# A change to a kernel

A Trainium2 kernel in Tile. Each change is traced through the code before it is run; then its result is given, and at the end why.

## The inputs

From the reference program:

~~~python
D_MODEL = 1024
BATCH = 1
SEQ = 512
DEPTH = 2
CTX_LEN = 256
GRID_W = 64
N_DIR = 2
MIX_W = 512
N_BRANCH = 3
HG_HEADS = 4
HG_DK = 128
HG_DV = MIX_W // HG_HEADS
ML_HEADS = 4
ML_DV = MIX_W // ML_HEADS
ML_DQK = ML_DV // 2
LRU_W = MIX_W
LRU_BLOCKS = 8
LRU_BD = LRU_W // LRU_BLOCKS
LRU_C = 8.0
CONV_W = 4
CONV_LEFT = 2
FFN_HIDDEN = ((8 * D_MODEL // 3 + 255) // 256) * 256
CHUNK = 64
EPS = 1e-6
NEG_BIG = -1e30
LB_TINY = 1e-30
IN_SIZES = (
    HG_HEADS * HG_DK,
    HG_HEADS * HG_DV,
    HG_HEADS * HG_DV,
    N_DIR * HG_HEADS * HG_DK,
    ML_HEADS * ML_DQK,
    ML_HEADS * ML_DQK,
    ML_HEADS * ML_DV,
    ML_HEADS * ML_DV,
    N_DIR * ML_HEADS,
    N_DIR * ML_HEADS,
    LRU_W,
    LRU_W,
    N_BRANCH * D_MODEL,
)
N_IN = sum(IN_SIZES)
ML_FGATE_IDX = 9
N_MIX_PARTS = 12
kernel_name = 'hybrid_hgrn2_mlstm_rglru_dit_trunk'
~~~

The reference program's inputs, by name, type and shape:

~~~text
x: float32 [1, 512, 1024]
c: float32 [1, 1024]
ctx: float32 [1, 256, 1024]
c_ctx: float32 [1024]
w_ada: float32 [2, 1024, 6144]
b_ada: float32 [2, 6144]
ln1: float32 [2, 1024]
w_in: float32 [2, 1024, 8208]
b_in: float32 [2, 8208]
hg_lb_raw: float32 [2, 2, 512]
hg_norm: float32 [2, 512]
ml_norm: float32 [2, 512]
conv_w: float32 [2, 4, 512]
conv_b: float32 [2, 512]
lru_gate_w: float32 [2, 2, 2, 8, 64, 64]
lru_gate_b: float32 [2, 2, 2, 512]
lru_lambda: float32 [2, 2, 512]
w_branch: float32 [2, 3, 512, 1024]
w_out: float32 [2, 1024, 1024]
ln2: float32 [2, 1024]
w_ffn_in: float32 [2, 1024, 5632]
w_ffn_out: float32 [2, 2816, 1024]
final_norm: float32 [1024]
~~~

## The kernel

This version passes the check below. Parts that the changes do not touch are left out, as marked.

~~~python
from contextlib import ExitStack
from itertools import chain
import concourse.bass as bass
import concourse.tile as tile
from concourse import mybir
from concourse._compat import with_exitstack
F32 = mybir.dt.float32
F32R = mybir.dt.float32r
I32 = mybir.dt.int32
U8 = mybir.dt.uint8
AF = mybir.ActivationFunctionType
OP = mybir.AluOpType
AX = mybir.AxisListType
D = 1024
NK = 8
CTX = 256
LAT = 512
T = CTX + LAT
NCH = 6
GW = 64
GR = 8
FFN = 2816
HID_PARTS = ((0, 8), (8, 8), (16, 6))
EPS = 1e-6
LRU_C = 8.0
GELU_C = 0.7978845608028654
O_Q, O_V, O_G, O_F = 0, 512, 1024, 1536
O_MQ, O_MK, O_MV, O_MO = 2560, 2816, 3072, 3584
O_IG, O_LX, O_LY, O_GATE = 4096, 4112, 4624, 5136
ORD = ((0, 1, 2, 3, 4, 5), (1, 0, 5, 4, 3, 2))
LEVELS = (1, 2, 4, 8, 16, 32, 64)
BUFS = {
    "q": 2, "F": 4, "K": 4, "Q": 3, "ks": 3, "kt": 2, "sd": 2, "o": 2, "th": 2, "z": 1, "v": 6,
    "bh": 8, "hid": 16, "gt": 2, "ny": 4, "tok": 6, "aw": 11, "jk": 1, "zs": 4, "adar": 2, "lt": 2, "xn": 8,
}
M_ORDER = (("v", 516), ("z", T), ("o", T), ("kt", T), ("ks", 384), ("F", T), ("sd", T), ("th", T), ("q", T), ("K", T), ("Q", T))
HOIST = 4000
@with_exitstack
def trunk_kernel(ctx: ExitStack, tc: tile.TileContext, a: dict, out: bass.AP):
    nc = tc.nc
    PSUM = bass.MemoryType.PSUM
    const = ctx.enter_context(tc.tile_pool(name="const", bufs=1))
    hp = ctx.enter_context(tc.tile_pool(name="hp", bufs=16))
    wp = ctx.enter_context(tc.tile_pool(name="wp", bufs=2))
    sm = ctx.enter_context(tc.tile_pool(name="sm", bufs=4))
    pp = ctx.enter_context(tc.tile_pool(name="pp", bufs=4, space=PSUM))
    dr = ctx.enter_context(tc.tile_pool(name="dr", bufs=1, space=bass.MemoryType.DRAM))
    n_names = [0]
    hoist = [0]
    part = [""]
    def nm(p):
        n_names[0] += 1
        return f"{part[0]}{p}{n_names[0]}"
    pool = [None]
    def S(tag, n=T, dt=F32, p=128):
        return pool[0].tile([p, n], dt, tag=tag, name=nm(tag), bufs=BUFS[tag])
    def phase(name, order=()):
        st = ExitStack()
        pool[0] = st.enter_context(tc.tile_pool(name=name, bufs=1, reuse_waits="tile"))
        for tag, n in order:
            S(tag, n)
        return st
    def H():
        return hp.tile([128, T], F32R, tag="h", name=nm("h"))
    def small(n, tag, p=128, dt=F32, bufs=4):
        return sm.tile([p, n], dt, tag=tag, name=nm(tag), bufs=bufs)
    def acc(dt=F32):
        return pp.tile([128, 512], dt, tag="acc", name=nm("acc"))
    def mx(dt=F32):
        return pp.tile([128, 512], dt, tag="mx", name=nm("mx"), bufs=2)
    def pl(dt=F32):
        return pp.tile([128, 512], dt, tag="pl", name=nm("pl"), bufs=2)
    def dram(shape):
        n = nm("d")
        return dr.tile(shape, F32, tag=n, name=n)
    def raw(ap, off, dims):
        return bass.AP(tensor=ap.tensor, offset=ap.offset + off, ap=[ap.ap[0]] + [list(d) for d in dims])
    V, ACT, G, PE = nc.vector, nc.scalar, nc.gpsimd, nc.tensor
    def ld(o, i):
        nc.sync.dma_start(o, i)
    ii = const.tile([128, 128], I32, name="ii")
    jj = const.tile([128, 128], I32, name="jj")
    G.iota(ii, pattern=[[0, 128]], base=0, channel_multiplier=1)
    G.iota(jj, pattern=[[1, 128]], base=0, channel_multiplier=0)
    ident = const.tile([128, 128], F32, name="ident")
    V.tensor_tensor(ident, ii, jj, op=OP.is_equal)
    ones = const.tile([128, 1], F32, name="ones")
    V.memset(ones, 1.0)
    crow = const.tile([16, 128], F32, name="crow")
    ld(crow[0:8], a["c"].rearrange("b (k p) -> (b k) p", p=128))
# ... lines 91 to 93 left out
    def tok_load(j0, j1):
        for j in range(j0, j1):
            t = S("tok", D)
            ld(t, a["ctx"][0, j * 128:(j + 1) * 128] if j < 2 else a["x"][0, (j - 2) * 128:(j - 1) * 128])
            tokst.append(t)
    def ada_src(l, s, j):
        return a["w_ada"][l][s * 256:(s + 1) * 256, j * 512:(j + 1) * 512].rearrange("(k p) c -> p k c", p=128)
    def aw_load(j):
        awt[j] = []
        for s in range(4):
            w = S("aw", 1024).rearrange("p (k c) -> p k c", k=2)
            ld(w, ada_src(0, s, j))
            awt[j].append(w)
    def rows(ap):
        return ap.rearrange("(r p) -> r p", p=128)
    vec = [{}, {}]
    negb, halfb = [None, None], [None, None]
    vtiles = []
    for l in range(2):
        specs = [
            [("b_ada", rows(a["b_ada"][l]), 48), ("ln1", rows(a["ln1"][l]), 8)],
            [("ln2", rows(a["ln2"][l]), 8), ("conv_w", a["conv_w"][l].rearrange("j (t p) -> (j t) p", p=128), 16),
             ("conv_b", rows(a["conv_b"][l]), 4),
# ... lines 117 to 123 left out
        for i, sp_ in enumerate(specs):
            n = sum(s[2] for s in sp_)
            vt_ = const.tile([128, n], F32, name=f"vec{l}{i}")
            vtiles.append((sp_, vt_, n))
            r = 0
            for name, src, k in sp_:
                vec[l][name] = vt_[:, r:r + k]
                r += k
    def vec_dma(i):
        sp_, vt_, n = vtiles[i]
        st = small(128, "vst", bufs=2)
        r = 0
        for name, src, k in sp_:
            ld(st[r:r + k], src)
            r += k
        return st
    def vec_load(i, st=None):
        _, vt_, n = vtiles[i]
        st = st or vec_dma(i)
        ps = pl()
        PE.transpose(ps[:, :n], st[:n], ident[:n, :n])
        V.tensor_copy(vt_, ps[:, :n])
    ps = pl()
    PE.transpose(ps[:, :16], crow, ident[:16, :16])
    csb = const.tile([128, 16], F32, name="csb")
    V.tensor_copy(csb, ps[:, :16])
    csg = const.tile([128, 16], F32, name="csg")
    ACT.activation(csg, csb, AF.Sigmoid)
    V.tensor_tensor(csg, csg, csb, op=OP.mult)
    csk = const.tile([128, 8, 2], F32, name="csk")
# ... lines 154 to 160 left out
    extra = [const.tile([128, T], F32, name=f"extra{i}") for i in range(2)]
    mod = [const.tile([128, 48, 2], F32, name=f"mod{l}") for l in range(2)]
    def split_w(w, n, wh, wl):
        ACT.activation(wh[:, :n], w[:, :n], AF.Copy)
        V.tensor_tensor(wl[:, :n], w[:, :n], wh[:, :n].bitcast(F32), op=OP.subtract)
    WN = 1088
    def wtiles():
        w = wp.tile([128, WN], F32, tag="w", name=nm("w"), bufs=2)
        wh = wp.tile([128, WN], F32R, tag="wh", name=nm("wh"), bufs=3)
        wl = wp.tile([128, WN], F32R, tag="wl", name=nm("wl"), bufs=3)
        return w, wh, wl
    def wload(src, r0, nk, c0, ncol, extra=None):
        with tc.high_priority(hoist[0]):
            w, wh, wl = wtiles()
            cw = ncol + (extra[1] if extra else 0)
            n = nk * cw
            v = w[:, :n].rearrange("p (k c) -> p k c", k=nk)
            ld(v[:, :, :ncol], src[r0:r0 + nk * 128, c0:c0 + ncol].rearrange("(k p) c -> p k c", p=128))
            if extra:
                ld(v[:, :, ncol:], src[r0:r0 + nk * 128, extra[0]:extra[0] + extra[1]].rearrange("(k p) c -> p k c", p=128))
            split_w(w, n, wh, wl)
        return (wh[:, :n].rearrange("p (k c) -> p k c", k=nk), wl[:, :n].rearrange("p (k c) -> p k c", k=nk))
    def ada_bias(l, j, p2):
        b = vec[l]["b_ada"][:, 4 * j:4 * j + 4]
        V.tensor_tensor(mod[l][:, 4 * j:4 * j + 4, :], p2, b[:, :, None].to_broadcast([128, 4, 2]), op=OP.add)
    def ada_pe(j):
        ps = pl()
        for s in range(4):
            w = awt[j][s]
            for k in range(2):
                kk = 2 * s + k
                PE.matmul(ps[0:2, :], csk[:, kk, :], w[:, k, :], start=kk == 0, stop=kk == 7)
        with tc.high_priority(HOIST):
            rw = S("adar", 512, p=2)
            V.tensor_copy(rw, ps[0:2, :])
            p2 = pl()
            for i in range(4):
                PE.transpose(p2[:, 2 * i:2 * i + 2], rw[:, i * 128:(i + 1) * 128], ident[0:2, 0:2])
            ada_bias(0, j, p2[:, 0:8].rearrange("p (i s) -> p i s", s=2))
    def ada_acc(ac, kk, wv):
        for i in range(2):
            if kk == 0:
                V.tensor_scalar(ac[i], wv, csk[:, kk, i:i + 1], None, op0=OP.mult)
            else:
                V.scalar_tensor_tensor(ac[i], wv, csk[:, kk, i:i + 1], ac[i], op0=OP.mult, op1=OP.add)
    def ada_reduce(l, j, ac):
        p2 = pl()
        for i in range(4):
            for k in range(2):
                PE.matmul(p2[:, 2 * i + k:2 * i + k + 1], ac[k][:, i * 128:(i + 1) * 128], ones, start=True, stop=True)
        ada_bias(l, j, p2[:, 0:8].rearrange("p (i s) -> p i s", s=2))
    def ada_steps(l, js):
        for j in js:
            ac = None
            for s in range(4):
                was, part[0] = part[0], f"ada{l}_{j}_"
                w = wp.tile([128, WN], F32, tag="w", name=nm("w"), bufs=2)
                wv = w[:, :1024].rearrange("p (k c) -> p k c", k=2)
                with tc.high_priority(HOIST):
                    ld(wv, ada_src(l, s, j))
                if s == 0:
                    ac = [S("ny", 512), S("ny", 512)]
                for k in range(2):
                    ada_acc(ac, 2 * s + k, wv[:, k, :])
                if s == 3:
                    ada_reduce(l, j, ac)
                part[0] = was
                yield
    nsc = [[const.tile([128, 8, 2], F32, name=f"nsc{l}{i}") for i in range(2)] for l in range(2)]
    def norm_scale(l, i, m0, m1):
        part = (1, 4)[i]
        lnv = vec[l][("ln1", "ln2")[i]]
        V.scalar_tensor_tensor(nsc[l][i][:, m0:m1], mod[l][:, part * 8 + m0:part * 8 + m1, :], 1.0,
                               lnv[:, m0:m1, None].to_broadcast([128, m1 - m0, 2]), op0=OP.add, op1=OP.mult)
    def rsqrt(o, x, shape, scale, eps, tag):
        n = 1
        for k in shape:
            n *= k
        def small(_, tg, dt=F32):
            t = sm.tile([128, n], dt, tag=tg, name=nm(tg))
            return t.rearrange("p (h c) -> p h c", h=shape[0]) if len(shape) > 1 else t
        h = small(n, tag + "h")
        V.tensor_scalar(h, x, scale, eps, op0=OP.mult, op1=OP.add)
        ti = small(n, tag + "i", dt=I32)
        V.tensor_scalar(ti, h.bitcast(I32), 1, None, op0=OP.logical_shift_right)
        V.tensor_scalar(ti, ti, -1, 0x5F3759DF, op0=OP.mult, op1=OP.add)
        y = ti.bitcast(F32)
        for it in range(3):
            t = small(n, tag + "t")
            V.tensor_tensor(t, y, y, op=OP.mult)
            V.scalar_tensor_tensor(t, t, -0.5, h, op0=OP.mult, op1=OP.mult)
            y2 = o if it == 2 else small(n, tag + "y")
            V.scalar_tensor_tensor(y2, t, 1.5, y, op0=OP.add, op1=OP.mult)
            y = y2
    def log1p_exp_neg_abs(o, x, n, tag):
        e = small(n, tag + "e", bufs=1)
        ACT.activation(e, x, AF.Abs)
        ACT.activation(e, e, AF.Exp, scale=-1.0)
        t = small(n, tag + "u", bufs=1)
        V.tensor_scalar(t, e, 2.0, None, op0=OP.add)
        V.reciprocal(t, t)
        V.tensor_tensor(e, e, t, op=OP.mult)
        y2 = small(n, tag + "v", bufs=1)
        V.tensor_tensor(y2, e, e, op=OP.mult)
# ... lines 265 to 268 left out
        V.scalar_tensor_tensor(p, p, 1.0, e, op0=OP.add, op1=OP.mult)
        V.tensor_scalar(o, p, 2.0, None, op0=OP.mult)
    class Stat:
        def __init__(self, n, w):
            self.n, self.w, self.sq = n, w, None
        def add(self, x):
            with tc.high_priority(HOIST):
                t = S("gt", self.w)[:, :self.n]
                ACT.activation(t, x, AF.Square)
                if self.sq is None:
                    self.sq = t
                else:
                    V.tensor_tensor(self.sq, self.sq, t, op=OP.add)
        def bcast(self):
            nch = self.n // 128
            ps = mx()
            for c in range(nch):
                PE.matmul(ps[:, c:c + 1], self.sq[:, c * 128:(c + 1) * 128], ones, start=True, stop=True)
            rs = small(nch, "nrs")
            rsqrt(rs, ps[:, :nch], (nch,), 1.0 / D, EPS, "nr")
            pb = mx()
            for c in range(nch):
                PE.transpose(pb[:, c * 128:(c + 1) * 128], rs[:, c:c + 1].to_broadcast([128, 128]), ident)
            return pb
    def norm_mod(l, i, xs, st, segs, hv):
        n = st.n
        with tc.high_priority(HOIST):
            pb = st.bcast()
        shift = (0, 3)[i]
        for m in range(NK):
            y = S("ny", 512)[:, :n]
            for o0, o1, s, view in segs:
                hi, lo = hv(m, o0, o1)
                sh = mod[l][:, shift * 8 + m, s:s + 1]
                yv = y[:, o0:o1]
                V.scalar_tensor_tensor(yv, xs[m][:, o0:o1], nsc[l][i][:, m, s:s + 1], pb[:, o0:o1], op0=OP.mult, op1=OP.mult)
                if view:
                    yv = view(yv)
                ACT.activation(hi, yv, AF.Identity, bias=sh)
                V.scalar_tensor_tensor(lo, yv, sh, hi.bitcast(F32), op0=OP.add, op1=OP.subtract)
    def dense(w, ah, al, groups, nk=NK, ao=0):
        wh, wl = w
        for off, n in groups:
            ps = acc()
            i = 0
            for k in range(nk):
                for A, B in ((wh, ah), (wh, al), (wl, ah)):
                    PE.matmul(ps[:, :n], A[:, k, :], B[k][:, off - ao:off - ao + n], start=(i == 0), stop=(i == 3 * nk - 1))
                    i += 1
            yield ps[:, :n], off, n
    ALL = ((0, 512), (512, 256))
    HG3 = ((0, 384), (384, 384))
    LATG = ((256, 512),)
    xsp = [dram([128, T]) for m in range(NK)]
    sp8, nsp8 = [], []
    lb = const.tile([128, 2, 8], F32, name="lb")
    oml = const.tile([128, 2, 8], F32, name="oml")
    lbm = const.tile([128, 2, 8], F32, name="lbm")
    def late_consts():
        for i in range(1, len(vtiles)):
            vec_load(i)
        for l in range(2):
            nb = const.tile([128, 32], F32, name=f"negb{l}")
            V.tensor_scalar(nb, vec[l]["b_lo"], -1.0, None, op0=OP.mult)
            negb[l] = nb
            hb = const.tile([128, 64], F32, name=f"halfb{l}")
            V.tensor_scalar(hb[:, :32], vec[l]["b_lo"], 0.5, None, op0=OP.mult)
            V.tensor_scalar(hb[:, 32:], vec[l]["b_hi"], 0.5, None, op0=OP.mult)
            halfb[l] = hb
    def lb_consts():
        lr = vec[0]["lb"].rearrange("p (l d) -> p l d", l=2)
        lmx = small(8, "lbmx", bufs=1)
        V.tensor_tensor(lmx, lr[:, 0], lr[:, 1], op=OP.max)
        le = small(16, "lbe", bufs=1).rearrange("p (l d) -> p l d", l=2)
        V.tensor_tensor(le, lr, lmx[:, None, :].to_broadcast([128, 2, 8]), op=OP.subtract)
        ACT.activation(le, le, AF.Exp)
        lsum = small(8, "lbs", bufs=1)
        V.tensor_tensor(lsum, le[:, 0], le[:, 1], op=OP.add)
        V.reciprocal(lsum, lsum)
        V.tensor_tensor(le, le, lsum[:, None, :].to_broadcast([128, 2, 8]), op=OP.mult)
        V.tensor_tensor(lb[:, 0], le[:, 0], le[:, 0], op=OP.subtract)
        V.tensor_tensor(lb[:, 1], le[:, 0], le[:, 1], op=OP.add)
# ... lines 351 to 353 left out
    def sp_consts():
        for l in range(2):
            nl = small(8, "spn", bufs=1)
            V.tensor_scalar(nl, vec[l]["lam"], -1.0, None, op0=OP.mult)
            l1 = small(8, "spl", bufs=1)
            log1p_exp_neg_abs(l1, nl, 8, "sp")
            V.tensor_scalar(nl, nl, 0.0, None, op0=OP.max)
            s8 = const.tile([128, 8], F32, name=f"sp8{l}")
            V.tensor_tensor(s8, nl, l1, op=OP.add)
            V.tensor_scalar(s8, s8, LRU_C, None, op0=OP.mult)
            n8 = const.tile([128, 8], F32, name=f"nsp8{l}")
            V.tensor_scalar(n8, s8, -1.0, None, op0=OP.mult)
            sp8.append(s8)
            nsp8.append(n8)
    hh = [H() for _ in range(NK)]
    hl = [H() for _ in range(NK)]
    part[0] = "st_"
    trs = small(6, "trs", bufs=1)
    tss = small(6, "tss", bufs=1)
    GRP = ((0, 2, 1), (2, 6, 0))
    tp = {}
    def st_norm(g):
        g0, g1, _ = GRP[g]
        for c in range(g0, g1):
            junk = S("jk", D)
            ACT.activation(junk, tokst[c], AF.Square, accum_out=tss[:, c:c + 1])
        with tc.high_priority(HOIST):
            rsqrt(trs[:, g0:g1], tss[:, g0:g1], (g1 - g0,), 1.0 / D, EPS, "tr")
            for c in range(g0, g1):
                V.tensor_scalar(tokst[c], tokst[c], trs[:, c:c + 1], None, op0=OP.mult)
    def st_transpose(g, m0):
        c0, c1, _ = GRP[g]
        for m in range(m0, m0 + 4):
            if g == 0 and m % 2 == 0:
                pc = mx()
            tp[m, g] = acc() if g else pc[:, (m % 2) * 256:(m % 2 + 1) * 256]
            for c in range(c0, c1):
                PE.transpose(tp[m, g][:, (c - c0) * 128:(c - c0 + 1) * 128], tokst[c][:, m * 128:(m + 1) * 128], ident)
    def st_mod(g, m0):
        c0, c1, s_ = GRP[g]
        n = (c1 - c0) * 128
        for m in range(m0, m0 + 4):
            sl = slice(c0 * 128, c1 * 128)
            sc, sh = nsc[0][0][:, m, s_:s_ + 1], mod[0][:, m, s_:s_ + 1]
            ps = tp[m, g]
            z = S("zs", 512)[:, :n]
# ... lines 400 to 411 left out
    ada_pe(2)
    norm_scale(0, 0, 0, 4)
    st_transpose(0, 0)
    st_mod(0, 0)
# ... lines 416 to 419 left out
    ada_pe(3)
    with tc.high_priority(HOIST):
        norm_scale(0, 0, 4, 8)
    for g in range(2):
        st_transpose(g, 4)
        with tc.high_priority(HOIST if g == 0 else 0):
            st_mod(g, 4)
    mlmask = const.tile([128, 2, 128], F32, name="mlmask")
    V.tensor_tensor(mlmask[:, 0], ii, jj, op=OP.is_le)
    V.tensor_tensor(mlmask[:, 1], ii, jj, op=OP.is_ge)
    V.tensor_scalar(mlmask, mlmask, 1.0, 1e30, op0=OP.subtract, op1=OP.mult)
    xr = const.tile([128, 128], I32, name="xr")
    V.tensor_tensor(xr, ii, jj, op=OP.bitwise_xor)
    lmask = {}
    for c in LEVELS:
        lt = S("lt", 128)
        V.tensor_scalar(lt, xr, float(2 * c), None, op0=OP.is_lt)
        lmask[c] = const.tile([128, 128], U8, name=f"lm{c}")
        V.scalar_tensor_tensor(lmask[c], xr, float(c), lt, op0=OP.is_ge, op1=OP.mult)
    stp.close()
    rst = const.tile([64, T], F32, name="rst")
# ... lines 441 to 443 left out
    Pm = [[const.tile([128, 3, 128], F32, name=f"P{i}{g}") for g in range(2)] for i in range(2)]
# ... lines 445 to 447 left out
    def bcol(l, c0):
        if c0 < 4096:
            return vec[l]["b_lo"][:, c0 // 128:c0 // 128 + 1]
        i = (c0 - 4112) // 128
        return vec[l]["b_hi"][:, i:i + 1]
    def nbcol(l, c0):
        return negb[l][:, c0 // 128:c0 // 128 + 1]
    def hbcol(l, c0):
        i = c0 // 128 if c0 < 4096 else 32 + (c0 - 4112) // 128
        return halfb[l][:, i:i + 1]
    qs = (nc.sync, nc.scalar)
    def layer(l, hh, hl):
        out_ch = range(NCH) if l == 0 else range(2, NCH)
        t0 = 0 if l == 0 else 256
        OG = ALL if l == 0 else LATG
        OT = slice(t0, T)
        no = T - t0
        c0_, nco = out_ch[0], len(out_ch)
        w_in = a["w_in"][l]
        def proj(c0, groups):
            w = wload(w_in, 0, NK, c0, 128)
            yield from dense(w, hh, hl, groups)
        def proj_tok(c0, ncol, extra, cb, ws=None):
            if ws is None:
                ws = [wload(w_in, kh * 512, 4, c0, ncol, extra) for kh in range(2)]
            n = ncol + (extra[1] if extra else 0)
            for c in range(NCH):
                ps = acc()
                i = 0
                for k in range(NK):
                    wh, wl = ws[k // 4]
                    for A, B in ((hh, wh), (hl, wh), (hh, wl)):
                        PE.matmul(ps[:, :n], A[k][:, c * 128:(c + 1) * 128], B[:, k % 4, :], start=(i == 0),
                                  stop=(i == 23))
                        i += 1
# ... lines 483 to 490 left out
        def v_half(hf):
            part[0] = f"L{l}v{hf}_"
            def cb(c, ps):
                V.tensor_tensor(vt[hf][c // 2][:, c % 2, :], ps[:, :256], vb[:, hf * 256:(hf + 1) * 256], op=OP.add)
            proj_tok(O_V + hf * 256, 256, None, cb, v0w if l == 0 and hf == 0 else None)
        def vhg(c, h):
            return vt[h // 2][c // 2][:, c % 2, (h % 2) * 128:(h % 2 + 1) * 128]
# ... lines 498 to 500 left out
        def head_norm_out(os_, nw, gts, zs, tagp, zt="z"):
            k = len(os_)
            red = small(k * 6, tagp + "red", bufs=2).rearrange("p (h c) -> p h c", h=k)
            for i, o in enumerate(os_):
# ... lines 505 to 511 left out
            for i, o in enumerate(os_):
                ov = o.rearrange("p (c v) -> p c v", c=NCH)[:, c0_:]
                V.tensor_tensor(ov, ov, rs[:, i, c0_:, None].to_broadcast([128, nco, 128]), op=OP.mult)
                z = S(zt)
                for off, n in OG:
                    ps = mx()
                    for c in range(off // 128, (off + n) // 128):
                        PE.transpose(ps[:, c * 128 - off:(c + 1) * 128 - off], o[:, c * 128:(c + 1) * 128], ident)
                    V.scalar_tensor_tensor(z[:, off:off + n], ps[:, :n], nw(i), gts[i][:, off:off + n], op0=OP.mult, op1=OP.mult)
                ld(zs[i][:, OT], z[:, OT])
        def hgrn(h):
            part[0] = f"L{l}hg{h}_"
            P = Pm[h % 2]
            q = S("q")
            gt = S("th")
            def silu_proj(dst, col):
                for ps, off, n in proj(col, OG):
                    sl = dst[:, off:off + n]
                    ACT.activation(sl, ps, AF.Sigmoid, bias=bcol(l, col))
                    V.scalar_tensor_tensor(sl, ps, bcol(l, col), sl, op0=OP.add, op1=OP.mult)
            silu_proj(q, O_Q + h * 128)
            F = [S("F").rearrange("p (d t) -> p d t", d=2) for g in range(2)]
            K = [S("K").rearrange("p (d t) -> p d t", d=2) for g in range(2)]
# ... lines 535 to 548 left out
            Q = []
# ... lines 550 to 565 left out
            def comp(X, c, a0, a1):
                n = (a1 - a0) * 128
                dims = [[2 * c, n // (2 * c)], [384 + c, 2]] + ([[1, c]] if c > 1 else [])
                return raw(X[:, 0, 0:1], a0 * 128, dims)
# ... lines 570 to 651 left out
        def lru(i):
# ... lines 653 to 657 left out
            cw = lambda j: vec[l]["conv_w"][:, j * 4 + i:j * 4 + i + 1]
            V.tensor_scalar(xc, x, cw(2), vec[l]["conv_b"][:, i:i + 1], op0=OP.mult, op1=OP.add)
            for s0, s1 in ((0, CTX), (CTX, T)):
                for j, dlt in ((0, -2), (1, -1), (3, 1)):
# ... lines 662 to 669 left out
            for d in range(2):
                s_r, s_i = S("K"), S("K")
                for z, dst in ((0, s_r), (1, s_i)):
                    bi = (d * 2 + z) * 4 + i
                    for off, n in ALL:
                        ps = pl()
                        PE.matmul(ps[:, :n], wg[:, 2 * d + z], xc[:, off:off + n], start=True, stop=True)
                        ACT.activation(dst[:, off:off + n], ps[:, :n], AF.Sigmoid, bias=vec[l]["gate_b"][:, bi:bi + 1])
                av = S("Q")
                ACT.activation(av, s_r, AF.Exp, scale=nsp8[l][:, d * 4 + i:d * 4 + i + 1])
# ... lines 680 to 689 left out
                else:
                    V.tensor_tensor_scan(hd[:, 255::-1], av[:, 255::-1], s_i[:, 255::-1], 0.0, op0=OP.mult, op1=OP.add)
                    V.tensor_tensor_scan(hd[:, 767:255:-1], av[:, 767:255:-1], s_i[:, 767:255:-1], hd[:, 0:1], op0=OP.mult, op1=OP.add)
                hs.append(hd)
            y, t2 = S("o"), S("sd")
            th = t2
# ... lines 696 to 705 left out
        for i in range(4):
            lru(i)
        part[0] = f"L{l}mg_"
        mv = [S("v", 516).rearrange("p (h v) -> p h v", v=129)[:, :4] for c in range(NCH)]
        Gi = S("ks", NCH * 64).rearrange("p (c r) -> p c r", c=NCH)
# ... lines 711 to 715 left out
            def cb(c, ps, hf=hf):
                V.tensor_tensor(mv[c][:, 2 * hf:2 * hf + 2, 0:128], ps[:, :256].rearrange("p (h v) -> p h v", h=2),
                                vbm[:, hf * 256:(hf + 1) * 256].rearrange("p (h v) -> p h v", h=2), op=OP.add)
                if hf == 1:
                    V.tensor_tensor(Gi[:, c].rearrange("p (d x) -> p d x", d=2)[:, :, 0:4],
                                    ps[:, 256:264].rearrange("p (d x) -> p d x", d=2),
                                    vbm[:, 512:520].rearrange("p (d x) -> p d x", d=2), op=OP.add)
                    V.tensor_tensor(fpre[:, c * 8:c * 8 + 8], ps[:, 264:272], vbm[:, 520:528], op=OP.add)
# ... lines 724 to 728 left out
        V.tensor_scalar(fpre, fpre, 0.0, None, op0=OP.min)
# ... lines 730 to 732 left out
        for Gx, R in ((Gi, Ri), (Gf, Rf)):
            for g in range(2):
                ps = mx()
                for c in range(3):
                    PE.transpose(ps[0:64, c * 128:(c + 1) * 128], Gx[:, 3 * g + c], ident)
                ACT.activation(R[:, g * 384:(g + 1) * 384], ps[0:64, :384], AF.Copy)
        m_, b_ = S("K", p=64), S("K", p=64)
# ... lines 740 to 751 left out
        V.tensor_tensor(Ri, Ri, b_, op=OP.subtract)
        V.tensor_tensor(b_, b_, m_, op=OP.subtract)
# ... lines 754 to 757 left out
        wi = S("Q", p=64)
        V.tensor_tensor(wi.rearrange("p (c t) -> p c t", t=128), uch, mp[:, :, None].to_broadcast([64, NCH, 128]), op=OP.add)
        ACT.activation(wi, wi, AF.Exp)
        du, dw = dram([8, T]), dram([8, T])
# ... lines 762 to 765 left out
        V.tensor_tensor(Rf.rearrange("p (c t) -> p c t", t=128), Ri.rearrange("p (c t) -> p c t", t=128),
                        ul[:, :, None].to_broadcast([64, NCH, 128]), op=OP.add)
        ACT.activation(Rf, Rf, AF.Exp)
        ACT.activation(m_, m_, AF.Exp, scale=-1.0)
        colt = []
        for nm_, R in (("cC", Ri), ("cW", Rf), ("cE", m_)):
            ct = small(NCH * 64, nm_, bufs=1)
            ps = mx()
            for c in range(NCH):
                PE.transpose(ps[:, c * 64:(c + 1) * 64], R[:, c * 128:(c + 1) * 128], ident[:64, :64])
            V.tensor_copy(ct, ps[:, :384])
            colt.append(ct.rearrange("p (c r) -> p c r", c=NCH))
        cC, cW, cE = colt
        def mlstm(p):
            part[0] = f"L{l}ml{p}_"
            qp, kp = S("q"), S("F")
            for ps, off, n in proj(O_MQ + p * 128, OG):
# ... lines 783 to 792 left out
            for g in range(2):
                ps = mx()
                for c in range(3):
                    PE.transpose(ps[:, c * 128:(c + 1) * 128], kp[:, (3 * g + c) * 128:(3 * g + c + 1) * 128], ident)
                ACT.activation(kt[:, g * 384:(g + 1) * 384], ps[:, :384], AF.Copy)
            wb, cst = [], []
            kws = []
            for d in range(2):
                kw = S("K")
                V.tensor_tensor(kw.rearrange("p (c h k) -> p c h k", c=NCH, h=2), kt.rearrange("p (c h k) -> p c h k", c=NCH, h=2),
                                cW[:, :, 32 * d + 2 * p:32 * d + 2 * p + 2, None].to_broadcast([128, NCH, 2, 64]), op=OP.mult)
                kws.append(kw)
            for d in range(2):
                w = S("K")
# ... lines 807 to 814 left out
                for i0 in (0, 3):
                    ups = mx()
                    for i in range(i0, min(i0 + 3, 5)):
                        c = ORD[d][i]
                        us[i] = ups[:, (i - i0) * 129:(i - i0 + 1) * 129]
                        for b in range(2):
                            PE.matmul(us[i][64 * b:64 * b + 64], kw[:, c * 128 + 64 * b:c * 128 + 64 * b + 64], mv[c][:, 2 * p + b, :],
                                      start=True, stop=True)
                for i in range(5):
                    c = ORD[d][i]
                    if i == 0:
                        V.tensor_copy(cs[:, 0], us[0])
                    else:
                        V.scalar_tensor_tensor(cs[:, i], cs[:, i - 1], dc[:, c:c + 1], us[i], op0=OP.mult, op1=OP.add)
                wb.append(w)
                cst.append(cs)
            hsl = [S("o"), S("o")]
            for c in out_ch:
# ... lines 833 to 843 left out
                for b in range(2):
                    ps = pl()
                    PE.matmul(ps[:, 0:128], kp[64 * b:64 * b + 64, c * 128:(c + 1) * 128],
                              qp[64 * b:64 * b + 64, c * 128:(c + 1) * 128], start=True, stop=True)
                    pu, uu = [t[:, :512].rearrange("p (d h t) -> p d h t", d=2, h=2)[:, :, b, :] for t in (pt, ub)]
                    V.tensor_tensor(pu, ps[:, None, 0:128].to_broadcast([128, 2, 128]), uu, op=OP.mult)
                for b in range(2):
                    po = mx()
                    for d in range(2):
                        ix = ORD[d].index(c) - 1
                        pv = po[:, d * 129:(d + 1) * 129]
                        k = 2 * d + b
                        PE.matmul(pv, pt[:, k * 128:(k + 1) * 128], mv[c][:, 2 * p + b, :], start=True, stop=ix < 0)
                        if ix >= 0:
                            PE.matmul(pv, wb[d][64 * b:64 * b + 64, c * 128:(c + 1) * 128],
                                      cst[d][64 * b:64 * b + 64, ix, :], start=False, stop=True)
                    rd = small(2, "mrd", bufs=4)
                    ACT.activation(rd, po[:, 0:258].rearrange("p (d v) -> p d v", v=129)[:, :, 128], AF.Abs)
# ... lines 862 to 865 left out
                    V.scalar_tensor_tensor(o, po[:, 129:257], rd[:, 1:2], o, op0=OP.mult, op1=OP.add)
            head_norm_out(hsl, lambda i: vec[l]["mln"][:, 2 * p + i:2 * p + i + 1], ths, zb[2 * p:2 * p + 2], "mn", "K")
        for p in range(2):
            mlstm(p)
        mpool.close()
        bpool = phase(f"B{l}")
        XO = t0
        def B(tag, dt=F32):
            return S(tag, no, dt)
        def gate(br, m, gt):
            col = O_GATE + br * D + m * 128
            for ps, off, n in proj(col, OG):
                ACT.activation(gt[:, off - XO:off - XO + n], ps, AF.Tanh, scale=0.5, bias=hbcol(l, col))
            return gt
        filler = iter(())
        if l == 0:
            filler = ada_steps(0, range(4, 10))
        part[0] = f"L{l}br0_"
        mg = [None] * NK
        for i, m in enumerate((6, 7, 0, 1, 2, 3, 4, 5)):
            mg[m] = gate(0, m, extra[i][:, :no] if i < 2 else B("hid"))
        mh, mlo = [], []
        for n_, (br, zs) in enumerate(((0, za), (2, zc), (1, zb))):
            part[0] = f"L{l}br{br}_"
            bh, bl = [], []
            for i in range(4):
# ... lines 892 to 895 left out
                V.tensor_tensor(zl, z, zh.bitcast(F32), op=OP.subtract)
                bh.append(zh)
                bl.append(zl)
            gts = [gate(br, m, B("gt")) for m in range(2)] if n_ else []
            for m in range(NK):
# ... lines 901 to 907 left out
                if n_ == 2:
                    h_, l_ = B("hid", F32R), B("hid", F32R)
                    ACT.activation(h_, mg[m], AF.Copy, scale=0.5)
                    V.scalar_tensor_tensor(l_, mg[m], 0.5, h_.bitcast(F32), op0=OP.mult, op1=OP.subtract)
                    mh.append(h_)
                    mlo.append(l_)
                    mg[m] = None
                next(filler, None)
                if n_ and m + 2 < NK:
                    gts.append(gate(br, m + 2, B("gt")))
        for _ in filler:
            pass
        part[0] = f"L{l}out_"
        GA = (0, 512) if l == 0 else (256, 256)
        GB = (512, 256)
        xs = []
        for m in range(NK):
            x = B("bh")
            if l == 0:
                tk = B("gt").rearrange("p (c t) -> p c t", t=128)
                ld(tk[:, 0:2], a["ctx"][0, :, m * 128:(m + 1) * 128].rearrange("(c p) d -> p c d", p=128))
                ld(tk[:, 2:6], a["x"][0, :, m * 128:(m + 1) * 128].rearrange("(c p) d -> p c d", p=128))
                for g in range(2):
                    ps = pl()
                    for c in range(3):
                        PE.transpose(ps[:, c * 128:(c + 1) * 128], tk[:, 3 * g + c], ident)
                    ACT.activation(x[:, g * 384:(g + 1) * 384], ps[:, :384], AF.Copy)
            else:
                ld(x, xsp[m][:, OT])
            xs.append(x)
        xn = xs if l == 0 else [S("xn", 512) for _ in range(NK)]
        h2h = [H() for _ in range(NK)]
        h2l = [H() for _ in range(NK)]
        def segs(off, n):
            return [(o, e, 1 if o < CTX else 0) for o, e in ((off, min(off + n, CTX)), (max(off, CTX), off + n)) if o < e]
        def resid(m, part, ps, off, n):
            for o, e, s_ in segs(off, n):
                xv = xn[m][:, o - XO:e - XO]
                with tc.high_priority(HOIST):
                    V.scalar_tensor_tensor(xv, ps[:, o - off:e - off], mod[l][:, part * 8 + m, s_:s_ + 1], xv, op0=OP.mult, op1=OP.add)
        if l == 0:
            norm_scale(0, 1, 0, 8)
        for off, n in (GA, GB):
            st = Stat(n, no)
            for m in range(NK):
                w = wload(a["w_out"][l], 0, NK, m * 128, 128)
                for ps, _, _ in dense(w, mh, mlo, ((off, n),), ao=XO):
                    if l == 0:
                        resid(m, 2, ps, off, n)
                    else:
                        c_ = (off - 256) // GR
                        xv = xs[m].rearrange("p (r c) -> p c r", c=GW)[:, c_:c_ + n // GR, :]
                        with tc.high_priority(HOIST):
                            V.scalar_tensor_tensor(xn[m][:, off - 256:off - 256 + n].rearrange("p (c r) -> p c r", r=GR),
                                               ps.rearrange("p (c r) -> p c r", r=GR), mod[l][:, 16 + m, 0:1], xv, op0=OP.mult, op1=OP.add)
                st.add(xn[m][:, off - XO:off - XO + n])
            norm_mod(l, 1, [x[:, off - XO:off - XO + n] for x in xn], st, [(o - off, e - off, s_, None) for o, e, s_ in segs(off, n)],
                     lambda m, o, e: (h2h[m][:, off + o:off + e], h2l[m][:, off + o:off + e]))
        w_fi, w_fo = a["w_ffn_in"][l], a["w_ffn_out"][l]
        if l == 0:
            filler = chain(ada_steps(0, (10, 11)), ada_steps(1, range(12)))
        hid = {}
        def ffn_in(j, up, w, groups):
            if not up:
                hid[j] = [B("gt"), None, None]
            elif hid[j][1] is None:
                hid[j][1:] = B("hid", F32R), B("hid", F32R)
            gt, zh, zl = hid[j]
            for ps, off, n in dense(w, h2h, h2l, groups):
                sl = slice(off - XO, off - XO + n)
                if not up:
                    ACT.activation(gt[:, sl], ps, AF.Sigmoid)
                    V.tensor_tensor(gt[:, sl], gt[:, sl], ps, op=OP.mult)
                else:
                    V.tensor_tensor(gt[:, sl], gt[:, sl], ps, op=OP.mult)
                    ACT.activation(zh[:, sl], gt[:, sl], AF.Copy)
                    V.tensor_tensor(zl[:, sl], gt[:, sl], zh[:, sl].bitcast(F32), op=OP.subtract)
        def wffn(j, up):
            return wload(w_fi, 0, NK, up * FFN + j * 128, 128)
        for pi, (j0, nj) in enumerate(HID_PARTS):
            part[0] = f"L{l}ffn{pi}_"
            units = [(j, up) for j in range(j0, j0 + nj) for up in range(2)]
            if pi == 0:
                ws = [wffn(*u) for u in units[:3]]
                for g in (GA, GB):
                    for u, w in zip(units[:3], ws):
                        if g is GB and not u[1]:
                            gt = hid[u[0]][0]
                            for ps, off, n in dense(w, h2h, h2l, (g,)):
                                sl = slice(off - XO, off - XO + n)
                                ACT.activation(gt[:, sl], ps, AF.Sigmoid)
                                V.tensor_tensor(gt[:, sl], gt[:, sl], ps, op=OP.mult)
                        else:
                            ffn_in(*u, w, (g,))
                units = units[3:]
            for j, up in units:
                for _ in range(1 + up):
                    next(filler, None)
                ffn_in(j, up, wffn(j, up), OG)
            dh = [hid[j][1] for j in range(j0, j0 + nj)]
            dl = [hid[j][2] for j in range(j0, j0 + nj)]
            if pi < 2:
                for m in range(NK):
                    w = wload(w_fo, j0 * 128, nj, m * 128, 128)
                    for ps, off, n in dense(w, dh, dl, OG, nk=nj, ao=XO):
                        resid(m, 5, ps, off, n)
        for _ in filler:
            pass
        if l == 0:
            norm_scale(1, 0, 0, 8)
            norm_scale(1, 1, 0, 8)
            nh, nl = [H() for _ in range(NK)], [H() for _ in range(NK)]
        else:
            nh = nl = None
            fnb = [B("bh") for _ in range(2)]
            for hf in range(2):
                ld(fnb[hf], bass.AP(tensor=a["final_norm"].tensor, offset=a["final_norm"][hf * 512:hf * 512 + 1].offset, ap=[[0, 128], [1, 512]]))
        for off, n in (GA, GB):
            if l == 0:
                st = Stat(n, no)
            else:
                tkp = [[t() for _ in range(2)] for t in (mx, pl)]
            for m in range(NK):
                w = wload(w_fo, j0 * 128, nj, m * 128, 128)
                for ps, _, _ in dense(w, dh, dl, ((off, n),), nk=nj, ao=XO):
                    resid(m, 5, ps, off, n)
                xv = xn[m][:, off - XO:off - XO + n]
                if l == 0:
                    st.add(xv)
                else:
                    for c in range(2):
                        PE.transpose(tkp[c][m // 4][:, (m % 4) * 128:(m % 4 + 1) * 128], xv[:, c * 128:(c + 1) * 128], ident)
            if l == 0:
                def hv(m, o, e):
                    if off + o < CTX:
                        return nh[m][:, off + o:off + e], nl[m][:, off + o:off + e]
                    r0, r1 = (off + o - CTX) // GW, (off + e - CTX) // GW
                    return [t[m][:, CTX:T].rearrange("p (c r) -> p r c", r=GR)[:, r0:r1, :] for t in (nh, nl)]
                norm_mod(1, 0, [x[:, off:off + n] for x in xn], st,
                         [(o - off, e - off, s_, (lambda y: y.rearrange("p (r c) -> p r c", c=GW)) if o >= CTX else None)
                          for o, e, s_ in segs(off, n)], hv)
                if off + n == T:
                    for m in range(NK):
                        ld(xsp[m][:, CTX:T], xn[m][:, CTX:T])
            else:
                for c in range(2):
                    ss = small(2, "fss")
                    for hf in range(2):
                        junk = S("ny", 512)
                        ACT.activation(junk, tkp[c][hf], AF.Square, accum_out=ss[:, hf:hf + 1])
                    s1 = small(1, "fs1")
                    V.tensor_tensor(s1, ss[:, 0:1], ss[:, 1:2], op=OP.add)
                    rs = small(1, "frs")
                    rsqrt(rs, s1, (1,), 1.0 / D, EPS, "fr")
                    cb_ = (off - 256) // GR + 16 * c
                    for hf in range(2):
                        o = B("bh")
                        V.scalar_tensor_tensor(o, tkp[c][hf], rs[:, 0:1], fnb[hf], op0=OP.mult, op1=OP.mult)
                        qs[hf].dma_start(out[0].rearrange("(r c) d -> c r d", c=GW)[cb_:cb_ + 16, :, hf * 512:(hf + 1) * 512], o)
        bpool.close()
        return nh, nl
    nh = layer(0, hh, hl)
    layer(1, nh[0], nh[1])
_INS = ['x', 'c', 'ctx', 'c_ctx', 'w_ada', 'b_ada', 'ln1', 'w_in', 'b_in', 'hg_lb_raw', 'hg_norm', 'ml_norm',
        'conv_w', 'conv_b', 'lru_gate_w', 'lru_gate_b', 'lru_lambda', 'w_branch', 'w_out', 'ln2',
        'w_ffn_in', 'w_ffn_out', 'final_norm']
_OUTS = [((1, 512, 1024), 'float32')]
def kernel(**inputs):
    import numpy as _np
    import concourse.bacc as _bacc
    import concourse.tile as _tile
    from concourse import mybir as _mybir
    from concourse.bass_utils import run_bass_kernel_spmd as _run
    nc = _bacc.Bacc("TRN2", target_bir_lowering=False, num_devices=1)
    arrays, args = {}, {}
    for name in _INS:
        v = _np.ascontiguousarray(inputs[name])
        arrays[f"in_{name}_dram"] = v
        args[name] = nc.dram_tensor(f"in_{name}_dram", v.shape, _mybir.dt.from_np(v.dtype), kind="ExternalInput").ap()
    outs = []
    for i, (shape, dtype) in enumerate(_OUTS):
        dt = _mybir.dt.from_np(_np.dtype(dtype))
        outs.append(nc.dram_tensor(f"out_{i}_dram", shape, dt, kind="ExternalOutput").ap())
    with _tile.TileContext(nc) as tc:
        trunk_kernel(tc, args, outs[0])
    r = _run(nc, [arrays], core_ids=[0])
    return r.results[0]["out_0_dram"]
~~~

## The check

Each version is built for the chip and then run in the instruction-level simulator with its race detector on. The run must end, and the outputs must be finite and agree with the reference within bounds. A version can fail by a data race, a semaphore race, a deadlock, NaN or inf, wrong values, a read of memory that it has not written, or a refusal by the build. The simulator fills memory that was never written with NaN and refuses most reads of bytes that still belong to an earlier tile. Tile gives a tile its slot at its first write; tiles of one tag take their slots in the order in which the code first writes them, while other ready work may be reordered; a deadlock over slots is found when the kernel is built. The race detector takes semaphore waits and drains, with what follows from them, as order. Queue order serves between TensorE's matmuls and transposes, except in the row-tile case below; on another engine it does not order a compute instruction's write after an earlier compute instruction's read, whatever the distance. It also counts as data races, when nothing orders them, two engines on one PSUM bank and 32-partition quadrant, reads included; two matmuls from different row tiles of one tiling mode into one bank and quadrant; and two Pool instructions in which different Q7 cores both read or both write the same 16 partitions, the cores being counted from each operand's start partition. A wait on an engine's compute instruction covers its earlier compute instructions. Most reads of SBUF or PSUM bytes last written under another tensor's name are refused, padding included.

## Change 1, to the kernel above

~~~diff
--- before.py
+++ after.py
@@ -35,6 +35,8 @@
 }
 M_ORDER = (("v", 516), ("z", T), ("o", T), ("kt", T), ("ks", 384), ("F", T), ("sd", T), ("th", T), ("q", T), ("K", T), ("Q", T))
 HOIST = 4000
+LOWER = 3000
+NHELD = 4
 @with_exitstack
 def trunk_kernel(ctx: ExitStack, tc: tile.TileContext, a: dict, out: bass.AP):
     nc = tc.nc
@@ -198,19 +200,23 @@
                 PE.transpose(p2[:, 2 * i:2 * i + 2], rw[:, i * 128:(i + 1) * 128], ident[0:2, 0:2])
             ada_bias(0, j, p2[:, 0:8].rearrange("p (i s) -> p i s", s=2))
     def ada_acc(ac, kk, wv):
-        for i in range(2):
+        for i in range(len(ac)):
             if kk == 0:
                 V.tensor_scalar(ac[i], wv, csk[:, kk, i:i + 1], None, op0=OP.mult)
             else:
                 V.scalar_tensor_tensor(ac[i], wv, csk[:, kk, i:i + 1], ac[i], op0=OP.mult, op1=OP.add)
     def ada_reduce(l, j, ac):
         p2 = pl()
+        n = len(ac)
         for i in range(4):
-            for k in range(2):
-                PE.matmul(p2[:, 2 * i + k:2 * i + k + 1], ac[k][:, i * 128:(i + 1) * 128], ones, start=True, stop=True)
-        ada_bias(l, j, p2[:, 0:8].rearrange("p (i s) -> p i s", s=2))
-    def ada_steps(l, js):
+            for k in range(n):
+                PE.matmul(p2[:, n * i + k:n * i + k + 1], ac[k][:, i * 128:(i + 1) * 128], ones, start=True, stop=True)
+        b = vec[l]["b_ada"][:, 4 * j:4 * j + 4]
+        V.tensor_tensor(mod[l][:, 4 * j:4 * j + 4, :n], p2[:, 0:4 * n].rearrange("p (i s) -> p i s", s=n),
+                        b[:, :, None].to_broadcast([128, 4, n]), op=OP.add)
+    def ada_steps(l, js, held=None):
         for j in js:
+            nv = 2 if l == 0 or j < 4 else 1
             ac = None
             for s in range(4):
                 was, part[0] = part[0], f"ada{l}_{j}_"
@@ -219,19 +225,23 @@
                 with tc.high_priority(HOIST):
                     ld(wv, ada_src(l, s, j))
                 if s == 0:
-                    ac = [S("ny", 512), S("ny", 512)]
+                    ac = [S("ny", 512) for _ in range(nv)] if held is None else [S("hid")[:, :512]]
                 for k in range(2):
                     ada_acc(ac, 2 * s + k, wv[:, k, :])
                 if s == 3:
-                    ada_reduce(l, j, ac)
+                    if held is None:
+                        ada_reduce(l, j, ac)
+                    else:
+                        held.append((l, j, ac))
                 part[0] = was
                 yield
     nsc = [[const.tile([128, 8, 2], F32, name=f"nsc{l}{i}") for i in range(2)] for l in range(2)]
     def norm_scale(l, i, m0, m1):
         part = (1, 4)[i]
+        n = 1 if l and i else 2
         lnv = vec[l][("ln1", "ln2")[i]]
-        V.scalar_tensor_tensor(nsc[l][i][:, m0:m1], mod[l][:, part * 8 + m0:part * 8 + m1, :], 1.0,
-                               lnv[:, m0:m1, None].to_broadcast([128, m1 - m0, 2]), op0=OP.add, op1=OP.mult)
+        V.scalar_tensor_tensor(nsc[l][i][:, m0:m1, :n], mod[l][:, part * 8 + m0:part * 8 + m1, :n], 1.0,
+                               lnv[:, m0:m1, None].to_broadcast([128, m1 - m0, n]), op0=OP.add, op1=OP.mult)
     def rsqrt(o, x, shape, scale, eps, tag):
         n = 1
         for k in shape:
@@ -945,8 +955,7 @@
                 xv = xn[m][:, o - XO:e - XO]
                 with tc.high_priority(HOIST):
                     V.scalar_tensor_tensor(xv, ps[:, o - off:e - off], mod[l][:, part * 8 + m, s_:s_ + 1], xv, op0=OP.mult, op1=OP.add)
-        if l == 0:
-            norm_scale(0, 1, 0, 8)
+        norm_scale(l, 1, 0, 8)
         for off, n in (GA, GB):
             st = Stat(n, no)
             for m in range(NK):
@@ -965,8 +974,8 @@
                      lambda m, o, e: (h2h[m][:, off + o:off + e], h2l[m][:, off + o:off + e]))
         w_fi, w_fo = a["w_ffn_in"][l], a["w_ffn_out"][l]
         if l == 0:
-            filler = chain(ada_steps(0, (10, 11)), ada_steps(1, range(12)))
-        hid = {}
+            filler = chain(ada_steps(0, (10, 11)), ada_steps(1, range(12 - NHELD)))
+        hid, held = {}, []
         def ffn_in(j, up, w, groups):
             if not up:
                 hid[j] = [B("gt"), None, None]
@@ -987,6 +996,8 @@
         for pi, (j0, nj) in enumerate(HID_PARTS):
             part[0] = f"L{l}ffn{pi}_"
             units = [(j, up) for j in range(j0, j0 + nj) for up in range(2)]
+            if l == 0 and pi == 2:
+                filler = chain(filler, ada_steps(1, range(12 - NHELD, 12), held))
             if pi == 0:
                 ws = [wffn(*u) for u in units[:3]]
                 for g in (GA, GB):
@@ -1015,7 +1026,6 @@
             pass
         if l == 0:
             norm_scale(1, 0, 0, 8)
-            norm_scale(1, 1, 0, 8)
             nh, nl = [H() for _ in range(NK)], [H() for _ in range(NK)]
         else:
             nh = nl = None
@@ -1064,6 +1074,9 @@
                         o = B("bh")
                         V.scalar_tensor_tensor(o, tkp[c][hf], rs[:, 0:1], fnb[hf], op0=OP.mult, op1=OP.mult)
                         qs[hf].dma_start(out[0].rearrange("(r c) d -> c r d", c=GW)[cb_:cb_ + 16, :, hf * 512:(hf + 1) * 512], o)
+        with tc.high_priority(-LOWER):
+            for args in held:
+                ada_reduce(*args)
         bpool.close()
         return nh, nl
     nh = layer(0, hh, hl)
~~~

### Trace

1. The hunks, in order.
 - Constants `LOWER = 3000` and `NHELD = 4`.
 - `ada_acc` loops over `len(ac)`.
 - `ada_reduce` uses n = len(ac) PSUM columns per block (tag `pl`) and writes `mod[l][:, 4j:4j+4, :n]`.
 - `ada_steps` gains `held` and nv; its accumulators are nv `ny` tiles, or one `hid` tile.
 - With `held`, the reduction is appended to a list.
 - `norm_scale` uses n = 1 for l = 1, i = 1.
 - In `layer`, `norm_scale(l, 1, 0, 8)` now runs in both layers, and the layer-0 call `norm_scale(1, 1, 0, 8)` is removed.
 - The filler for layer 1 is cut to j = 0..7; j = 8..11 are chained in at pi == 2.
 - Held reductions are emitted at the end of the layer, at lowered priority, before `bpool.close()`.

2. Are the one-variant columns enough? For l = 1, nv = 2 for j < 4, so `mod[1]` columns 0..15 (parts 0 and 1) carry both variants. For j = 4..11, only `[:, 16:48, 0]` is written. The printed reads of `mod[1]` are these:
 - `norm_mod(1, 0, ...)` at the end of layer 0 uses shift part 0 with s 0 or 1, and `nsc[1][0]` comes from part 1. Both lie in columns 0..15.
 - Layer 1 uses `mod[l][:, 16 + m, 0:1]`.
 - `resid(m, 5, ...)` and the shift of part 3 take s_ from `segs`. GA = (256, 256) and GB = (512, 256), so the context piece has o = 256, e = min(512, 256) = 256 and is dropped by `if o < e`. Only `1 if o < CTX else 0` = 0 remains.

 So variant 1 of columns 16..47 is never read there. `norm_scale(1, 1)` reads `mod[1][:, 32:40, :1]`, and `nsc[1][1][:, m, 0:1]` is what layer 1 reads. No unwritten column is touched.

3. Layer 0's `norm_scale(0, 1)`: `1 if l and i else 2` gives 2 for l = 0, and `ada_steps(0, ...)` has nv = 2. `norm_scale(1, 0)` also gets 2. Unchanged values.

4. `ada_reduce` shapes. For n = 2, columns 2i+k as before. For n = 1, columns 0..3, each a 128-row stationary `ac[0][:, i*128:(i+1)*128]` against `ones` [128, 1]. Each is a lone `start=True, stop=True` group. The Trainium skill's PSUM page says a first matmul clears bits over the whole bank, not data, so the columns already written keep their sums. The Vector read takes `p2[:, 0:4]` as [128, 4, 1], matching the bias and the output; one PSUM input, one SBUF input, fp32. Legal.

5. Which steps run when? Before pi == 2 the filler has 2·4 + 8·4 = 40 steps. At pi 0, `units[3:]` leaves 13 units: seven up (two steps each) and six gate (one each), so 20. At pi 1, 8·3 = 24. That is 44 ≥ 40, so the first chain is exhausted before pi 2. At pi 2, four j values give 16 steps, and 6·3 = 18 calls cover them. `chain(filler, ...)` evaluates its argument at the call, so no self-reference arises. `held` is the list made by `hid, held = {}, []` above. All j = 0..7 are reduced before `norm_scale(1, 0, 0, 8)`.

6. Does tag `hid` have room? It has 16 buffers. Part 1 uses 8·2 = 16, whose last reads are the `w_fo` matmuls at m = 7, written before pi 2 begins. Part 2 takes 6·2 = 12, plus four held, exactly 16. First writes by trip: unit (16, 0) takes step 1, so the j = 8 accumulator comes first; unit (16, 1) takes steps 2 and 3, then two tiles; (17, 0) step 4 ends j = 8; (17, 1) step 5 starts j = 9. The last, j = 11, starts at step 13, during the fifth gate unit. No further `hid` tile is written in layer 0, so nothing needs a seventeenth slot while the held four live on. Width is S("hid") = 768 fp32 for layer 0, the same as `B("hid")`, so the pool does not grow.

7. Can the `w` ring (2 buffers) lock with the held accumulator? The j = 8 s = 0 weight tile waits for a `hid` slot before it is consumed. That slot waits for part 1's output matmuls, whose own `w` tiles were written earlier in the code and so hold their slots first. Their `wh`/`wl` slots depend on earlier matmuls only. No later `w` is needed to free an earlier one, so the circle does not form, though DMA loads are hoisted.

8. Who writes the held bytes? At kk = 0 `V.tensor_scalar(ac[0], wv, ...)` writes all 512 columns; kk = 1..7 read and rewrite them. The reduction reads columns 0..511. Columns 512..767 of the slot are never read. The accumulator is written under its own tile name, so no stale bytes of part 1 enter.

9. Lowered priority and the close. Could layer 1 overrun the held tiles? The reductions are emitted before `bpool.close()`, so each tile's release follows its matmuls, and the next pool waits per tile (`reuse_waits="tile"`). The reductions need only the accumulator and a `pl` slot. Later `pl` tiles, such as those of `lru`, are first written after these four; earlier `pl` tiles are freed by layer-0 work. Nothing in layer 1 is a precondition of a reduction. Lateness costs time, while a cycle would need an edge from layer 1 back, and there is none. Some `hgrn` and `lru` lines are left out, but they all come later in code order.

10. `high_priority(-LOWER)` with a negative amount: the kernel passes 0 and positive amounts; whether a negative one is refused is not shown. Read as a shift of the priority, it only reorders ready work. In layer 1 `held` is empty and the block traces nothing.

11. Does the moved `norm_scale(1, 1)` see finished data? It stands in layer 1, after the reductions in code, and reads `mod[1]` columns 32..39 written by the Vector bias adds of j = 8 and 9. Tile tracks that read after write. Parts 3 and 5 (j = 6, 7, 10, 11) are likewise written before their reads. `ln2` of layer 1 belongs to the constants filled by `late_consts`. The removed call leaves no reader of `nsc[1][1]` in layer 0.

12. Weighing: values, slots, order and shapes close on printed lines. The riskiest new access is the late matmul read of the four `hid` accumulators, closed by the 12 + 4 = 16 slot count and by the reductions standing before `bpool.close()`. The remaining doubt is the negative priority and how the builder schedules it. The forecast is a pass.

Verdict before the run: it passes the check (chance of passing: 85 in 100).

### Result

The version passed the check.

## Why change 1 passed

A near version read memory that it had not written, or went out of bounds:

~~~text
RuntimeError: Attempt to read data for sbuf tensor mod1_144 (id: 42) accessed memory that's partially uninitialized
~~~

From that version to this one:

~~~diff
--- before.py
+++ after.py
@@ -239,7 +239,8 @@
     def norm_scale(l, i, m0, m1):
         part = (1, 4)[i]
+        n = 1 if l and i else 2
         lnv = vec[l][("ln1", "ln2")[i]]
-        V.scalar_tensor_tensor(nsc[l][i][:, m0:m1], mod[l][:, part * 8 + m0:part * 8 + m1, :], 1.0,
-                               lnv[:, m0:m1, None].to_broadcast([128, m1 - m0, 2]), op0=OP.add, op1=OP.mult)
+        V.scalar_tensor_tensor(nsc[l][i][:, m0:m1, :n], mod[l][:, part * 8 + m0:part * 8 + m1, :n], 1.0,
+                               lnv[:, m0:m1, None].to_broadcast([128, m1 - m0, n]), op0=OP.add, op1=OP.mult)
     def rsqrt(o, x, shape, scale, eps, tag):
         n = 1
~~~

In layer 1 the modulation columns for `j` from 4 to 11 are now computed for one variant only: `nv = 2 if l == 0 or j < 4 else 1`, and `ada_reduce` writes `mod[l][:, 4 * j:4 * j + 4, :n]`. So `mod[1][:, 16:48, 1]` is never written, and every reader must avoid it.

The reader most exposed is `norm_scale(1, 1, 0, 8)`. With part 4 it takes columns 32 to 39, and the old `mod[l][:, part * 8 + m0:part * 8 + m1, :]` takes both variants: 16 values per partition, 8 of them unwritten. The line `n = 1 if l and i else 2` narrows the read, the `nsc` write and the broadcast to one variant. The near version differs in exactly this, and its message names `mod1_144` as "partially uninitialized", which fits those 8 values.

The other readers hold. `norm_scale(1, 0, 0, 8)` still takes two variants of columns 8 to 15, filled by `j` 2 and 3. In layer 1 the context piece of `segs` is empty, so `s_` is 0.

The deciding rule, refusal of a read of unwritten bytes, comes from the check and the message. The late reductions stand before `bpool.close()`, and 12 plus 4 `hid` tiles fit the 16 slots.

On a chip. No chip run of this version is shown, and a pass in the simulator leaves that open.

The trace in hindsight. Step 2 decided it, with step 3 for layer 0: it named `norm_scale(1, 1)` and its `:1` read, the place where the near version failed. Step 12 ranked the `hid` read as riskier; the near run shows the `mod[1]` read was the one that breaks.

Step 6 is false as worded after the fifth gate unit: "No further `hid` tile is written in layer 0". Units (20, 1) and (21, 1) still write two each, four more. They are inside the 12 already counted, so the total of 16 stands.

Step 10 rested on a guess about a negative `high_priority`; the pass shows the build accepts it. Step 9's doubt about layer 1's left-out lines is settled for this build: no deadlock or race was reported.

To carry over. When a change stops computing one variant of a table, list every reader of those columns, full-width slices such as `norm_scale`'s included, and check that each is narrowed to what is still written.
